# A change to a kernel

A Trainium2 kernel in raw Bass. Each change is traced through the code before it is run; then its result is given, and at the end why.

## The inputs

From the reference program:

~~~python
D_MODEL = 1024
BATCH = 1
SEQ = 512
DEPTH = 4
N_MIXERS = 4
EPS = 1e-6
CONV_WIDTH = 1024
CONV_K = 3
FOX_HEADS = 8
FOX_HEAD_DIM = 128
FOX_WIDTH = FOX_HEADS * FOX_HEAD_DIM
Q_BLOCK = 128
GDN_HEADS = 8
GDN_HEAD_DIM = 128
GDN_WIDTH = GDN_HEADS * GDN_HEAD_DIM
GDN_CONV_K = 4
GDN_CHUNK = 64
SWA_HEADS = 16
SWA_KV_HEADS = 4
SWA_GROUP = SWA_HEADS // SWA_KV_HEADS
SWA_HEAD_DIM = 64
SWA_WIDTH = SWA_HEADS * SWA_HEAD_DIM
SWA_KV_WIDTH = SWA_KV_HEADS * SWA_HEAD_DIM
WINDOW = 128
ROPE_THETA = 10000.0
N_CONV_LAYERS = (DEPTH + 3) // 4
N_FOX_LAYERS = (DEPTH + 2) // 4
N_GDN_LAYERS = (DEPTH + 1) // 4
N_SWA_LAYERS = DEPTH // 4
DEPTH_2 = 1
N_MEM = 256
SB_HEADS = 8
SB_HEAD_DIM = 64
SB_WIDTH = SB_HEADS * SB_HEAD_DIM
ML_HEADS = 4
ML_HEAD_DIM = 128
ML_WIDTH = ML_HEADS * ML_HEAD_DIM
ML_CONV = 4
ML_CHUNK = 128
XA_HEADS = 4
XA_HEAD_DIM = 128
XA_WIDTH = XA_HEADS * XA_HEAD_DIM
N_BRANCH = 3
D_FF = 2816
FF_CONV = 3
IN_TOTAL = sum(IN_SIZES)
_drawn_inputs = setup_inputs
def setup_inputs(seed=0):
    out = dict(first_inputs(seed))
    for name, value in second_inputs(seed + 1).items():
        if name != "x":
            out[name + "_2"] = value
    return out
def setup_inputs(seed=0):
    import zlib
    import numpy as np
    out = dict(_drawn_inputs(seed))
    spreads = {}
    factors = {'swa_sinks': 8.0,
     'g_mix_2': 4.313,
     'ml_conv_b_2': 64.0,
     'ml_b_i_2': 200.0,
     'ml_g_out_2': 34.358,
     'g_mem_2': 8.0,
     'xa_g_q_2': 8.0,
     'xa_g_k_2': 8.0,
     'g_ffn_2': 13.55,
     'ff_conv_b_2': 27.482}
    for name, (base, spread) in spreads.items():
        noise = np.random.default_rng([zlib.crc32(name.encode()), seed]).standard_normal(out[name].shape)
        drawn = base * np.exp(spread * noise) if base else spread * noise
        out[name] = __import__('jax').numpy.asarray(drawn.astype(out[name].dtype))
    for name, factor in factors.items():
        out[name] = (out[name] * factor).astype(out[name].dtype)
    return out
~~~

## The kernel

This version passes the check below. Parts that the changes do not touch are left out, as marked.

~~~python
from contextlib import ExitStack
import numpy as np
import concourse.bass as bass
from concourse import mybir
P = 128
T = 512
D = 1024
NT = T // P
ND = D // P
MEM = 256
FOX_H = GDN_H = 8
ML_H = XA_H = 4
SWA_H, SWA_KV = 16, 4
SB_H = 8
HD = 64
# ... lines 16 to 19 left out
KU = 8
RAW, SPLIT, BANKS = 3, 3, 3
def stream():
    units, tiles = [], {}
    def tile(weight, i, kc, cols, operand, tokens=T, k0=0, tag=None):
        tiles[tag or (weight, i)] = len(tiles)
        for k in range(0, kc, KU):
            n = min(KU, kc - k)
            units.append((weight, i, k0 + k, n, cols, operand, tokens, k == 0, k + n == kc, len(tiles) - 1))
    def residual(weight):
        for i in range(ND):
            tile(weight, i, ND, P, "y")
    for j in range(ND):
        for part in (1, 2, 0, 3):
# ... lines 34 to 37 left out
        for part in range(4):
# ... lines 39 to 43 left out
        for part in range(4):
# ... lines 45 to 47 left out
        tile("swa_w_in", i, ND, P, "xw3")
    for j in range(ND):
        tile("swa_w_in", j, ND, P, "xw3")
        tile("swa_w_in", 12 + j, ND, P, "xw3")
# ... lines 52 to 57 left out
        for part in range(4):
            tile("w_ml", part * ML_H + h, ND, P, "xw4")
    for j in range(SB_H // 2):
        for part in range(3):
# ... lines 62 to 81 left out
UNITS, TILES = stream()
# ... lines 83 to 88 left out
COL = {}
for _n, _k in COL_NAMES:
    COL[_n] = sum(k for _, k in COL_NAMES[:len(COL)])
NCOL = sum(k for _, k in COL_NAMES)
# ... lines 93 to 101 stand in the diff
    p, f = np.arange(P)[:, None], np.arange(P)[None, :]
    m = {"ident": p == f, "ones": p >= 0 * f, "mean_d": (p >= 0 * f) / D, "mean_h": (p >= 0 * f) / P,
         "upper_incl": f >= p, "upper": f > p, "neg_lower_incl": -1.0 * (f <= p), "neg_ones": -1.0 * (p >= 0 * f),
         "causal_add": np.where(f <= p, 0, NEG), "window_add": np.where(f > p, 0, NEG)}
    half = HD // 2
    rot = np.zeros((P, P))
    for o in range(P):
        lo = o % HD < half
        rot[o + half if lo else o - half, o] = -1.0 if lo else 1.0
    m["rot"] = rot
    for g in range(2):
        dup = 1.0 * (p == g * HD + f % HD)
# ... lines 114 to 123 left out
def inv_freq():
    half = HD // 2
    freq = (np.float32(10000.0) ** (-np.arange(half, dtype=np.float32) / np.float32(half))).astype(np.float32)
    return np.ascontiguousarray(freq[np.arange(P) % half][:, None])
def block_program(nc, a, out):
    f32, f32r, i32 = mybir.dt.float32, mybir.dt.float32r, mybir.dt.int32
    ALU, ACT, AX = mybir.AluOpType, mybir.ActivationFunctionType, mybir.AxisListType
    mult, add, sub, mx, mn = ALU.mult, ALU.add, ALU.subtract, ALU.max, ALU.min
    with ExitStack() as ctx:
        def sb(name, shape, dt=f32):
            return ctx.enter_context(nc.sbuf_tensor(name, shape, dt))
        sems = {}
        def s(name):
            if name not in sems:
                sems[name] = ctx.enter_context(nc.semaphore(name))
            return sems[name]
        x = sb("x", [P, ND, T])
        xw_hi, xw_lo = sb("xw_hi", [P, ND, T], f32r), sb("xw_lo", [P, ND, T], f32r)
        y_hi, y_lo = sb("y_hi", [P, 8, T], f32r), sb("y_lo", [P, 8, T], f32r)
# ... lines 143 to 146 left out
        w_hi, w_lo = sb("w_hi", [P, SPLIT, KU * P], f32r), sb("w_lo", [P, SPLIT, KU * P], f32r)
        rstd = sb("rstd", [P, T])
        cols, mats = sb("cols", [P, NCOL]), sb("mats", [P, len(MATS), P])
        rows = sb("rows", [8, len(ROW_NAMES)])
        freq, sinks = sb("freq", [P, 1]), sb("sinks", [P, SWA_H])
        v_tmp, sq = sb("v_tmp", [P, T]), sb("sq", [P, 3, T])
        ARENA = 12560
        arena = sb("arena", [P, ARENA])
        ps_lin = ctx.enter_context(nc.psum_tensor("ps_lin", [P, BANKS, T], f32))
        ps_att = ctx.enter_context(nc.psum_tensor("ps_att", [P, 4, T], f32))
        ps_aux = ctx.enter_context(nc.psum_tensor("ps_aux", [P, T], f32))
        operands = {"y": (y_hi, y_lo), "merged": (xw_hi, xw_lo), "u": (y_hi, y_lo)}
        def carve():
            at = [0]
            def take(*shape):
                n = int(np.prod(shape))
                view = arena[:, at[0]:at[0] + n]
                at[0] += n
                assert at[0] <= ARENA, at[0]
                if len(shape) == 2:
                    view = view.rearrange("p (a b) -> p a b", a=shape[0])
                if len(shape) == 3:
                    view = view.rearrange("p (a b c) -> p a b c", a=shape[0], b=shape[1])
                return view
# ... lines 171 to 173 left out
        def mat(name):
            return mats[:, MAT[name], :]
# ... lines 176 to 180 left out
        def blk(ap, i, n=1):
            return ap[:, i * P:(i + n) * P]
        FOX_HD = ML_HD = XA_HD = P
        GDN_SCALE = P ** -0.5
        SWA_BASE = [0, P, 0, 2 * P]
        MAGIC = 1.5 * 2.0 ** 23
        TWO_PI = [2 * np.pi, 6.28125, float(np.float32(0.0019350051879882812)), 2 * np.pi - 6.28125 - 0.0019350051879882812]
        PI_F = float(np.nextafter(np.float32(np.pi), np.float32(0)))
# ... lines 189 to 191 left out
        A = carve()
        conv = dict(c=A(T), u=A(2 + T), t=A(T), b=A(T), z=A(T), s=A(T))
        A = carve()
        fox = dict(q=A(2, T), k=A(2, T), v=A(2, T), z=A(2, T), L=A(NT, T), PT=A(NT, T), cb=A(T), vt=A(NT, P),
                   c=A(T), ab=A(T), r1=A(T), ones=A(T), st=A(3, NT))
        A = carve()
        gdn = dict(q=A(2, T), k=A(2, T), v=A(2, T), z=A(2, T), kb=A(T), qd=A(2, T), DT=A(T), LT=A(T), Tm=A(T), U=A(T),
                   QK=A(T), eG=A(2, T), kd=A(T), beta=A(T), g=A(T), u=A(3 + T), t=A(T), n=A(T),
                   S=A(P), cols=A(4, NT, 8), ea=A(1))
        gdn.update(be=gdn["kb"], el=gdn["qd"][:, 0, :], r1=gdn["DT"], r2=gdn["LT"], r3=gdn["kd"], ones=gdn["QK"],
# ... lines 202 to 210 stand in the diff
        kv_end = 2 * ND * MEM
        mem_k, mem_v = mk[:, 0:XA_H, :], mk[:, XA_H:2 * XA_H, :]
        A = carve()
        A(2 * XA_H * MEM)
        ml = dict(q=A(2, T), k=A(2, T), v=A(T), o=A(2, T), u=A(3 + T), t=A(T), m=A(T), nm=A(T), M=A(T), em=A(T),
                  rn=A(T), den=A(T), t2=A(T), ST=A(W4), vt=A(NT, P), gc=A(NT, 4))
        ml.update(g=ml["t2"], ones=ml["rn"], r1=ml["den"])
        A = carve()
# ... lines 219 to 223 left out
        A = carve()
        A(2 * XA_H * MEM)
        xa = dict(q=A(4, T), L=A(NT, MEM), PT=A(2, T), n=A(T), st=A(3, NT))
        mg = dict(m=A(ND, T), sg=A(2, T), t=A(T))
        A = carve()
        ff = dict(v=A(2 + T), g=A(2 + T), tv=A(T), tg=A(2, T), s=A(2, T))
        A = carve()
        A(2 * XA_H * MEM)
        xf = A(ND, T)
        def tile_of(weight, i):
            return TILES[(weight, i)]
        def bank_read(t):
            return s(f"evacuated{t % BANKS}")
        def reads(t):
            return t // BANKS + 1
        GDN_FILL = {"tok": 4, "squares": 4, "A": 5, "U0": 3}
        BRANCHES = ("w_sb_out_2", "w_ml_out_2", "w_xa_out_2")
        NORM_COL = [("norm_w", 0), ("norm_w", ND), ("norm_w", 2 * ND), ("norm_w", 3 * ND), ("g_mix_2", 0), ("g_ffn_2", 0)]
# ... lines 242 to 244 left out
        def _(sp):
            def weights(n):
                w, i, k0, kc, c = UNITS[n][:5]
                sp.dma_start(raw[:, n % RAW, 0:kc * c], a[w][i][:, k0 * c:(k0 + kc) * c]).then_inc(s(f"w_raw{n % RAW}"), 16)
# ... lines 249 to 266 left out
        def _(pool):
# ... lines 268 to 274 left out
        def _(dve):
            count = {}
            def made(name):
                count[name] = count.get(name, 0) + 1
                return count[name]
            def step(ins):
                ins.then_inc(s("dve_step"), 1)
                dve.wait_ge(s("dve_step"), made("dve_step"))
            def tt(o, p, q, op):
                return dve.tensor_tensor(o, p, q, op)
            def ts(o, p, a1, op0, a2=None, op1=None):
                return dve.tensor_scalar(o, p, a1, a2, op0, op1) if op1 else dve.tensor_scalar(o, p, a1, None, op0)
            def stt(o, p, sc, q, op0, op1):
                return dve.scalar_tensor_tensor(o, p, sc, q, op0, op1)
            lo_done = [0]
            def subtract(n):
                kc, c = UNITS[n][3], UNITS[n][4]
                dve.wait_ge(s("w_rounded"), n + 1)
                tt(w_lo[:, n % SPLIT, 0:kc * c], raw[:, n % RAW, 0:kc * c], w_hi[:, n % SPLIT, 0:kc * c].bitcast(f32), sub).then_inc(s("w_split"), 1)
                lo_done[0] = n + 1
            def weights(t):
                while lo_done[0] < min(LAST_UNIT[t] + SPLIT, len(UNITS)):
                    subtract(lo_done[0])
            def take(t, ahead=True):
                if ahead:
                    weights(t)
                assert lo_done[0] > LAST_UNIT[t]
                dve.wait_ge(s("unit_done"), LAST_UNIT[t] + 1)
                return ps_lin[:, t % BANKS, :], f"evacuated{t % BANKS}"
            def evac(t, dst, n=P, tokens=T, scale=None, ahead=True):
                ps, freed = take(t, ahead)
                tt(dst, ps[0:n, 0:tokens], (rstd if scale is None else scale)[0:n, 0:tokens], mult).then_inc(s(freed), 1)
                dve.wait_ge(s(freed), made(freed))
            def split(src, hi, lo, ready):
                step(dve.tensor_copy(hi, src))
                tt(lo, src, hi.bitcast(f32), sub).then_inc(s(ready), 1)
                dve.wait_ge(s(ready), made(ready))
            def normed(m, norm):
                name, base = NORM_COL[norm]
                ts(xw_hi[:, m, :], x[:, m, :], col(name, base + m), mult).then_inc(s("x_ready"), 1)
                dve.wait_ge(s("x_ready"), made("x_ready"))
                stt(xw_lo[:, m, :], x[:, m, :], col(name, base + m), xw_hi[:, m, :].bitcast(f32), mult, sub).then_inc(s("xw_ready"), 1)
                dve.wait_ge(s("xw_ready"), made("xw_ready"))
            def add_square(k, m):
                if k and m:
                    dve.wait_ge(s("sq_ready"), ND * k + m + 1)
                    tt(sq[:, 0, :], sq[:, 0, :], sq[:, 1 + m % 2, :], add).then_inc(s("sq_added"), 1)
                    dve.wait_ge(s("sq_added"), made("sq_added"))
            def residual(tiles, norm, beside=None):
                for m in range(ND):
                    ps, freed = take(tiles[m])
                    tt(x[:, m, :], x[:, m, :], ps, add).then_inc(s(freed), 1)
                    dve.wait_ge(s(freed), made(freed))
                    if norm is not None:
                        normed(m, norm)
                    if m and norm is not None:
                        add_square(norm if norm < 4 else 6, m - 1)
                    if beside:
                        beside(m)
                add_square(norm if norm < 4 else 6, ND - 1)
            def conv_taps(t, u, taps, weight, stride, j, bias=None, signal=None):
# ... lines 336 to 392 left out
                        step(dve.tensor_reduce(st[:, 0, i:i + 1], F["L"][:, i, 0:n], AX.X, mx))
# ... lines 394 to 409 left out
                        dve.tensor_copy(F["PT"][:, j, j * P:], ps_att[:, j, j * P:]).then_inc(s("fox_pt_dve"), 1)
# ... lines 411 to 576 left out
            def mem_normed(m):
                if m == 0:
                    dve.wait_ge(s("mem_sq"), 4)
                    for n in (4, 2, 1):
                        tt(mem_sq[:, 0:n * MEM], mem_sq[:, 0:n * MEM], mem_sq[:, n * MEM:2 * n * MEM], add).then_inc(s("mem_added"), 1)
# ... lines 582 to 601 stand in the diff
                for g in range(2):
                    dve.wait_ge(s("swa_kdup"), 2 * kt + g + 1)
                    step(tt(F["k"][:, 2 * kt + g, :], ps_att[:, 2 * g, :], F["cos"], mult))
                    step(tt(F["qr"], ps_att[:, 2 * g + 1, :], F["sin"], mult))
# ... lines 606 to 668 stand in the diff
                tt(x[:, m, :], x[:, m, :], ps, add).then_inc(s(freed), 1)
                dve.wait_ge(s(freed), made(freed))
                ts(xf[:, m, :], x[:, m, :], col("final_norm_w", m), mult).then_inc(s("x_ready"), 1)
                dve.wait_ge(s("x_ready"), made("x_ready"))
                if m:
                    add_square(4, m - 1)
            add_square(4, ND - 1)
            dve.wait_ge(s("rstd_mem"), 1)
            def memory(i):
                evac(tile_of("w_mem_kv_2", i), (mem_k if i < XA_H else mem_v)[:, i % XA_H, :], tokens=MEM, scale=rstd_mem)
# ... lines 679 to 761 left out
            def sb_sums(n):
                W = F["W"][n % 4]
# ... lines 764 to 783 left out
                dve.tensor_copy(v_tmp[:], ps_aux[:]).then_inc(s("head_out"), 1)
# ... lines 785 to 791 left out
            for n in range(SB_H):
                j, even = n // 2, n % 2 == 0
                more = j < SB_H // 2 - 1
                if more:
                    sb_tile(0 if even else 2, j + 1)
                if even:
# ... lines 798 to 800 left out
                    src = ps_aux[:].rearrange("p (b c) -> p b c", b=NT)
                    for half in range(2):
                        d = slice(half * HD, (half + 1) * HD)
                        dve.tensor_copy(F["vp"][:, half, :, d], src[:, :, d]).then_inc(s("sb_v"), 1)
# ... lines 805 to 818 left out
            def gate_in(n):
                evac(tile_of("w_gate", n), mg["sg"][:, n % 2, :])
            def gate_out(n):
                b, m = n // ND, n % ND
                dve.wait_ge(s("gate_tanh"), n + 1)
                ps, freed = take(tile_of(BRANCHES[b], m))
                dst = mg["m"][:, m, :] if b == 0 else mg["t"]
                stt(dst, mg["sg"][:, n % 2, :], 1.0, ps, add, mult).then_inc(s(freed), 1)
                dve.wait_ge(s(freed), made(freed))
                if b:
                    step(tt(mg["m"][:, m, :], mg["m"][:, m, :], mg["t"], add))
            def xa_norm_q(h):
                dve.wait_ge(s("xa_qrn"), h + 1)
                stt(F["q"][:, h, :], F["q"][:, h, :], col("xa_g_q_2"), F["n"], mult, mult).then_inc(s("xa_q"), 1)
                dve.wait_ge(s("xa_q"), made("xa_q"))
            xa_norm_q(0)
            for h in range(XA_H):
                st = F["st"]
                for g in range(2):
                    dve.wait_ge(s("sm_scores"), SCORES["xa"] + 2 * h + g + 1)
                    last = dve.tensor_reduce(st[:, 0, 2 * g:2 * g + 2], ps_att[:, g, :].rearrange("p (a b) -> p a b", a=2), AX.X, mx)
                step(last)
                ts(st[:, 0, :], st[:, 0, :], -(XA_HD ** -0.5), mult).then_inc(s("sm_max"), 1)
                dve.wait_ge(s("sm_max"), made("sm_max"))
# ... lines 843 to 845 left out
                dve.wait_ge(s("sm_exp"), SM["xa"] + h + 1)
                step(dve.reciprocal(st[:, 2, :], st[:, 1, :]))
                tt(F["L"], F["L"], st[:, 2, :].unsqueeze(2).to_broadcast([P, NT, MEM]), mult).then_inc(s("sm_p"), 1)
                dve.wait_ge(s("sm_p"), made("sm_p"))
# ... lines 850 to 852 left out
                    dve.tensor_copy(F["PT"][:, b, :], ps_att[:, 2 + b, :]).then_inc(s("xa_pt"), 1)
# ... lines 854 to 856 left out
                dve.wait_ge(s("sm_out"), 16 + h + 1)
                dve.tensor_copy(v_tmp[:], ps_aux[:]).then_inc(s("head_out"), 1)
                dve.wait_ge(s("head_out"), made("head_out"))
# ... lines 860 to 870 left out
            step(dve.memset(F["g"][:, 0:2], 0.0))
            dve.wait_ge(s("rstd_ready"), 7)
            def down(g):
                for m in range(ND):
                    ps, freed = take(TILES[("down", g, m)])
                    tt(x[:, m, :], x[:, m, :], ps, add).then_inc(s(freed), 1)
                    dve.wait_ge(s(freed), made(freed))
            for c in range(NF):
                evac(tile_of("w_up_2", c), F["v"][:, 2:2 + T])
                conv_taps(F["tv"], F["v"], 3, "ff_conv_w_2", 2 * NF, c, bias=col("ff_conv_b_2", c))
                evac(tile_of("w_up_2", NF + c), F["g"][:, 2:2 + T])
                conv_taps(F["tg"][:, c % 2, :], F["g"], 3, "ff_conv_w_2", 2 * NF, NF + c, bias=col("ff_conv_b_2", NF + c), signal="ff_gate")
                dve.wait_ge(s("ff_silu"), c + 1)
                step(tt(v_tmp[:], F["tv"], F["s"][:, c % 2, :], mult))
# ... lines 885 to 889 left out
        def _(act):
            count = {}
            def made(name):
                count[name] = count.get(name, 0) + 1
                return count[name]
# ... lines 895 to 897 left out
            def activation(o, i, func, **k):
                if func in table and table[func] != loaded[0]:
                    loaded[0] = table[func]
                    act.preload_act_table_set(loaded[0])
                return act.activation(o, i, func, **k)
            def use(func):
                if table[func] != loaded[0]:
                    loaded[0] = table[func]
                    act.preload_act_table_set(loaded[0])
            def step(ins):
                ins.then_inc(s("act_step"), 1)
                act.wait_ge(s("act_step"), made("act_step"))
# ... lines 910 to 1065 left out
            for r in range(GDN_H + 1):
# ... lines 1067 to 1078 left out
                    gdn_head(r - 1, fill)
                while done < 4 * ND:
                    fill(1)
                for _ in pieces:
# ... lines 1083 to 1111 stand in the diff
                    for pairs in range(2):
# ... lines 1113 to 1118 stand in the diff
            F = ml
            R4 = slice(0, 4)
            act.wait_ge(s("softplus_in"), 3)
            step(activation(F["em"][R4, :], F["r1"][R4, :], ACT.Abs))
            step(activation(F["em"][R4, :], F["em"][R4, :], ACT.Exp, scale=-1.0))
            activation(F["em"][R4, :], F["em"][R4, :], ACT.Ln, bias=1.0).then_inc(s("softplus_out"), 1)
            act.wait_ge(s("softplus_out"), made("softplus_out"))
            act.wait_ge(bank_read(tile_of("w_mem_kv_2", XA_H - 1)), reads(tile_of("w_mem_kv_2", XA_H - 1)))
            activation(sq[:, 0:2, :].rearrange("p a b -> p (a b)"), mem_k.rearrange("p a b -> p (a b)"), ACT.Square).then_inc(s("xa_ksq"), 1)
# ... lines 1128 to 1130 left out
            for r in range(ML_H + 1):
                h = r - 1
                for part in range(4):
                    if h >= 0:
                        if part == 0:
                            act.wait_ge(s("ml_bc"), h + 1)
                            activation(F["M"], ps_aux[:], ACT.Copy).then_inc(s("ml_M"), 1)
# ... lines 1138 to 1225 left out
        def _(pe):
            waited = {}
            def need(name, n):
                if n > waited.get(name, 0):
                    pe.wait_ge(s(name), n)
                    waited[name] = n
            at = [0, 0]
            y_layer = {"conv_w_out": 0, "fox_w_out": 1, "gdn_w_out": 2, "swa_w_out": 3}
            def project(chunks):
                for _ in range(chunks):
                    n, k = at
                    weight, i, k0, kc, c, operand, tokens, first, last, t = UNITS[n]
                    slot, bank, kk = n % SPLIT, t % BANKS, k0 + k
                    if k == 0:
                        need("w_split", n + 1)
                        if first and t >= BANKS:
                            need(f"evacuated{bank}", reads(t - BANKS))
                    if operand.startswith("xw"):
                        need("xw_ready", ND * int(operand[2:]) + kk + 1)
                        hi, lo = xw_hi[:, kk, :], xw_lo[:, kk, :]
                    elif operand == "mem":
                        need("mem_ready", kk + 1)
                        hi, lo = (z[:, (kk % 2) * MEM:(kk % 2 + 1) * MEM] for z in y_at(8 + kk // 2))
                    else:
                        base = {"w_ml_out_2": 4, "w_xa_out_2": 8}.get(operand, 0)
                        ready = {"w_sb_out_2": ("sb_y", kk + 1), "w_ml_out_2": ("ml_y", kk + 1), "w_xa_out_2": ("xa_y", kk + 1),
                                 "merged": ("merged", kk + 1), "u": ("u_ready", kk + 1)}.get(operand)
                        need(*(ready or ("y_ready", ND * y_layer[weight] + kk + 1)))
                        hi, lo = y_at((base + kk) % 12)
                    wh, wl = w_hi[:, slot, k * c:(k + 1) * c], w_lo[:, slot, k * c:(k + 1) * c]
                    o = ps_lin[0:c, bank, 0:tokens]
                    pe.matmul(o, wh, hi, start=first and k == 0, stop=False)
                    pe.matmul(o, wh, lo, start=False, stop=False)
                    ins = pe.matmul(o, wl, hi, start=False, stop=last and k == kc - 1)
# ... lines 1260 to 1265 stand in the diff
                    while at[0] < len(UNITS) and UNITS[at[0]][9] == t:
                        project(1)
            aux_reader = [("rstd_ready", 1)]
            def aux(reader, n):
                last, aux_reader[0] = aux_reader[0], (reader, n)
                return s(last[0]), last[1]
            def mm(o, l, r, start=True, stop=True):
                return pe.matmul(o, l, r, start=start, stop=stop)
            def tr(o, i, n=P):
                return pe.transpose(o, i, mat("ident")[0:n, 0:n])
            def spread(o, rws, n, h):
                return mm(o, mat("ident")[0:n, h:h + 1].to_broadcast([n, P]), rws[0:n, :])
            def sum_squares(k):
                pe.wait_ge(*aux("rstd_ready", k + 1))
                pe.wait_ge(s("sq_added"), (ND - 1) * k)
                mm(ps_aux[:], mat("mean_d"), sq[:, 0, :]).then_inc(s("ss_done"), 1)
# ... lines 1282 to 1286 left out
            def first_tile(t, k):
                need("w_split", t + 1)
                need("xw_ready", k + 1)
                wh, wl = w_hi[:, t, k * P:(k + 1) * P], w_lo[:, t, k * P:(k + 1) * P]
# ... lines 1291 to 1380 left out
            def gdn_head(h, fill):
                q_, k_, v_ = (F[n][:, h % 2, :] for n in "qkv")
                X, Y, Z, V = (ps_att[:, i, :] for i in range(4))
# ... lines 1384 to 1483 left out
            pe.wait_ge(*aux("rstd_mem", 1))
            pe.wait_ge(s("mem_added"), 3)
            mm(ps_aux[:, 0:MEM], mat("mean_d"), mem_sq[:, 0:MEM]).then_inc(s("mem_ss"), 1)
# ... lines 1487 to 1489 left out
            for kt in range(2):
                t = tile_of("swa_w_in", 8 + kt)
                pe.wait_ge(bank_read(t), reads(t))
                pe.wait_ge(s("gdn_o"), GDN_H)
                pe.wait_ge(s("gdn_nw"), GDN_H)
                pe.wait_ge(s("swa_k"), 2 * kt)
                for g in range(2):
                    mm(ps_att[:, 2 * g, :], mat(f"dup{g}"), F["q"])
                    mm(ps_att[:, 2 * g + 1, :], mat(f"duprot{g}"), F["q"]).then_inc(s("swa_kdup"), 1)
# ... lines 1499 to 1505 stand in the diff
                        last.then_inc(s("v_turned"), 1)
                tile()
            def swa_rotate(j):
# ... lines 1509 to 1557 stand in the diff
            sum_squares(5)
            tile(2)
            F = ml
            EARLY = 3
            tile(EARLY)
            pe.wait_ge(s("rows_ready"), 2)
            pe.wait_ge(*aux("columns", 2))
# ... lines 1565 to 1569 left out
            for g in range(2):
                mm(ps_att[:, g, :], mat("mean_h"), sq[:, g, :]).then_inc(s("xa_kss"), 1)
            pe.wait_ge(bank_read(tile_of("w_mem_kv_2", 2 * XA_H - 1)), reads(tile_of("w_mem_kv_2", 2 * XA_H - 1)))
            pe.wait_ge(bank_read(tile_of("w_mem_kv_2", 2 * XA_H - 2)), reads(tile_of("w_mem_kv_2", 2 * XA_H - 2)))
# ... lines 1574 to 1648 left out
            for n in range(SB_H):
                j, even = n // 2, n % 2 == 0
                more = j < SB_H // 2 - 1
# ... lines 1652 to 1654 left out
                if even:
# ... lines 1656 to 1661 left out
                    last.then_inc(s("v_turned"), 1)
# ... lines 1663 to 1668 left out
            def xa_squares(h):
                pe.wait_ge(*aux("xa_qrn", h + 1))
                pe.wait_ge(s("xa_qsq"), h + 1)
                mm(ps_aux[:], mat("mean_h"), sq[:, h % 3, :]).then_inc(s("xa_qss"), 1)
            xa_squares(0)
            tile()
            for h in range(XA_H):
                pe.wait_ge(s("xa_q"), h + 1)
                for i in range(NT):
                    last = mm(ps_att[:, i // 2, (i % 2) * MEM:(i % 2 + 1) * MEM], blk(F["q"][:, h, :], i), mem_k[:, h, :])
                    if i % 2:
                        last.then_inc(s("sm_scores"), 1)
# ... lines 1681 to 1687 stand in the diff
                        last = tr(blk(ps_att[:, 2 + b, :], i), F["L"][:, i, b * P:(b + 1) * P])
                    last.then_inc(s("sm_turned"), 1)
                tile(2)
                pe.wait_ge(s("xa_pt"), 2 * (h + 1))
                pe.wait_ge(*aux("head_out", h + 21))
                for b in range(2):
                    last = mm(ps_aux[:], blk(mem_v[:, h, :], b), F["PT"][:, b, :], not b, bool(b))
                last.then_inc(s("sm_out"), 1)
# ... lines 1696 to 1706 left out
def kernel(**inputs):
# ... lines 1708 to 1710 left out
    fox, gdn, win = i["fox_w_in"][0], i["gdn_w_in"][0], i["w_in_2"][0]
    at = np.cumsum([0, 512, 512, 512, 512, 512, 512, 512, 4, 4, 512, 3072])
# ... lines 1713 to 1736 left out
~~~

## The check

Each version is built for the chip and then run in the instruction-level simulator with its race detector on. The run must end, and the outputs must be finite and agree with the reference within bounds. A version can fail by a data race, a semaphore race, a deadlock, NaN or inf, wrong values, a read of memory that it has not written, or a refusal by the build. The simulator fills memory that was never written with NaN and refuses most reads of bytes that still belong to an earlier tile. The race detector takes semaphore waits and drains, with what follows from them, as order. Queue order serves between TensorE's matmuls and transposes, except in the row-tile case below; on another engine it does not order a compute instruction's write after an earlier compute instruction's read, whatever the distance. It also counts as data races, when nothing orders them, two engines on one PSUM bank and 32-partition quadrant, reads included; two matmuls from different row tiles of one tiling mode into one bank and quadrant; and two Pool instructions in which different Q7 cores both read or both write the same 16 partitions, the cores being counted from each operand's start partition. A wait on an engine's compute instruction covers its earlier compute instructions. Most reads of SBUF or PSUM bytes last written under another tensor's name are refused, padding included.

## Change 1, to the kernel above

~~~diff
--- before.py
+++ after.py
@@ -93,9 +93,10 @@
 ROW_NAMES = ["fox_b_f", "gdn_a_log", "gdn_dt_bias", "ml_b_i_2", "ml_b_f_2"]
 SM = {"fox": 0, "swa": 32, "xa": 48}
 SCORES = {"fox": 0, "swa": 32, "xa": 64}
+SCALED = {"fox": 0, "swa": 32, "xa": 40}
 VT = {"fox": 0, "swa": 8, "xa": 10, "ml": 12, "sb": 16}
 MATS = ["ident", "ones", "mean_d", "mean_h", "upper_incl", "upper", "neg_lower_incl", "neg_ones",
-        "causal_add", "window_add", "rot"] + [f"dup{g}" for g in range(2)] + [f"duprot{g}" for g in range(2)] \
+        "window_add", "causal_add", "rot"] + [f"dup{g}" for g in range(2)] + [f"duprot{g}" for g in range(2)] \
     + ["before", "pairs0", "pairs12", "pairs34", "pairs56"]
 MAT = {n: i for i, n in enumerate(MATS)}
 def constants():
@@ -202,9 +203,9 @@
                    nwT=gdn["LT"], vn=gdn["Tm"], X=[None] + [spare[:, i, :] for i in range(6)], kbg=spare[:, 6, :], vb=spare[:, 7, :])
         mem_sq = arena[:, 0:ND * MEM]
         A = carve()
-        swa = dict(k=A(4, T), vp=A(4, 2, NT * P), cos=A(T), sin=A(T), q=A(T), qr=A(T), z=A(2, T), L0=A(NT, 2 * P),
+        swa = dict(k=A(4, T), v=A(2, T), cos=A(T), sin=A(T), q=A(T), qr=A(T), z=A(3, T), L=[A(NT, 2 * P) for _ in range(3)],
                    PT=A(2, 2 * NT - 1, P), st=A(8, NT), s2=v_tmp[:])
-        swa["L"] = [swa["L0"], sq[:, 1:3, :].rearrange("p a (b c) -> p (a b) c", b=2)]
+        swa["L"].append(sq[:, 1:3, :].rearrange("p a (b c) -> p (a b) c", b=2))
         A = carve()
         mk = A(2 * ND, MEM)
         memx = spare[:, 4:8, :].rearrange("p a (c t) -> p (a c) t", t=MEM)
@@ -582,20 +583,33 @@
                         dve.wait_ge(s("mem_added"), made("mem_added"))
                 step(ts(memv[0][:, m, :], memx[:, m, :], col("g_mem_2", m), mult))
                 stt(memv[1][:, m, :], memx[:, m, :], col("g_mem_2", m), memv[0][:, m, :].bitcast(f32), mult, sub).then_inc(s("mem_ready"), 1)
-            residual([tile_of("gdn_w_out", m) for m in range(ND)], 3, mem_normed)
+            def swa_angles():
+                F = swa
+                pos, ang, kk, rr = F["q"], F["qr"], F["s2"], F["sin"]
+                dve.wait_ge(s("pos_in"), 16)
+                step(dve.tensor_copy(ang, pos.bitcast(i32)))
+                step(ts(ang, ang, freq[:], mult))
+                yield
+                step(ts(kk, ang, 1.0 / TWO_PI[0], mult, MAGIC, add))
+                step(ts(kk, kk, -MAGIC, add))
+                for part in TWO_PI[1:]:
+                    yield
+                    step(stt(ang, kk, -part, ang, mult, add))
+                yield
+                ts(rr, ang, PI_F, mn, -PI_F, mx).then_inc(s("swa_angle"), 1)
+                dve.wait_ge(s("swa_angle"), made("swa_angle"))
+            angles = swa_angles()
+            def beside(m):
+                mem_normed(m)
+                if m:
+                    next(angles, None)
+            residual([tile_of("gdn_w_out", m) for m in range(ND)], 3, beside)
+            for _ in angles:
+                pass
             F = swa
+            for L in F["L"]:
+                step(dve.memset(L[:, 0, 0:P], 0.0))
             dve.wait_ge(s("rstd_ready"), 4)
-            dve.wait_ge(s("pos_in"), 16)
-            pos, ang, kk, rr = F["q"], F["qr"], F["s2"], F["sin"]
-            step(dve.tensor_copy(ang, pos.bitcast(i32)))
-            step(ts(ang, ang, freq[:], mult))
-            step(ts(kk, ang, 1.0 / TWO_PI[0], mult, MAGIC, add))
-            step(ts(kk, kk, -MAGIC, add))
-            for part in TWO_PI[1:]:
-                step(stt(ang, kk, -part, ang, mult, add))
-            ts(rr, ang, PI_F, mn, -PI_F, mx).then_inc(s("swa_angle"), 1)
-            dve.wait_ge(s("swa_angle"), made("swa_angle"))
-            step(dve.memset(F["vp"].rearrange("p a b c -> p (a b c)"), 0.0))
             dve.wait_ge(s("swa_sin"), 2)
             for kt in range(2):
                 evac(tile_of("swa_w_in", 8 + kt), F["q"], )
@@ -606,63 +620,69 @@
                     tt(F["k"][:, 2 * kt + g, :], F["k"][:, 2 * kt + g, :], F["qr"], add).then_inc(s("swa_k"), 1)
                     dve.wait_ge(s("swa_k"), made("swa_k"))
             for vt in range(2):
+                if vt:
+                    dve.wait_ge(s("v_turned"), VT["swa"] + vt)
                 evac(tile_of("swa_w_in", 10 + vt), F["q"])
-                dve.wait_ge(s("v_turned"), VT["swa"] + vt + 1)
-                for g in range(2):
-                    src = ps_aux[:].rearrange("p (b c) -> p b c", b=NT)[:, :, g * HD:(g + 1) * HD]
-                    for half in range(2):
-                        dst = F["vp"][:, 2 * vt + g, half, :].rearrange("p (b c) -> p b c", b=NT)
-                        dve.tensor_copy(dst[:, :, half * HD:(half + 1) * HD], src).then_inc(s("swa_v"), 1)
-                        dve.wait_ge(s("swa_v"), made("swa_v"))
-            for half in range(2):
-                step(dve.memset(F["L"][half][:, 0, 0:P], 0.0))
+            step(tt(F["cos"], F["cos"], rstd[:], mult))
+            step(tt(F["sin"], F["sin"], rstd[:], mult))
+            dve.wait_ge(s("v_turned"), VT["swa"] + 2)
+            def swa_query(j):
+                ps, _ = take(tile_of("swa_w_in", j))
+                tt(F["q"], ps, F["cos"], mult).then_inc(s("swa_qcos"), 1)
+                dve.wait_ge(s("swa_qcos"), j + 1)
             def swa_rope(j):
                 dve.wait_ge(s("swa_qrot"), j + 1)
-                step(tt(F["q"], F["qr"], F["cos"], mult))
                 step(tt(F["s2"], ps_aux[:], F["sin"], mult))
                 tt(F["q"], F["q"], F["s2"], add).then_inc(s("swa_q"), 1)
                 dve.wait_ge(s("swa_q"), made("swa_q"))
+            def swa_masked(j, half):
+                n, L, st = 2 * j + half, F["L"][2 * half + j % 2], F["st"][:, 4 * half:4 * half + 4, :]
+                masks = mats[:, MAT["window_add"]:MAT["window_add"] + 2, :].rearrange("p a b -> p (a b)")
+                if j > 1:
+                    dve.wait_ge(s("sm_turned"), SCORES["swa"] + 4 * (j - 1))
+                dve.wait_ge(s("sm_scores"), SCORES["swa"] + 4 * j + half + 1)
+                stt(L[:, 0, P:], ps_att[:, 2 * half, 0:P], HD ** -0.5, mat("causal_add"), mult, add)
+                stt(L[:, 1, :], ps_att[:, 2 * half, P:3 * P], HD ** -0.5, masks, mult, add)
+                dve.wait_ge(s("sm_scores"), SCORES["swa"] + 4 * j + 2 + half + 1)
+                step(stt(L[:, 2:4, :], ps_att[:, 2 * half + 1, :].rearrange("p (a b) -> p a b", a=2), HD ** -0.5,
+                         masks.unsqueeze(1).to_broadcast([P, 2, 2 * P]), mult, add))
+                dve.tensor_reduce(st[:, 0, 0:1], L[:, 0, P:], AX.X, mx)
+                step(dve.tensor_reduce(st[:, 0, 1:], L[:, 1:, :], AX.X, mx))
+                ts(st[:, 0, :], st[:, 0, :], sinks[:, n:n + 1], mx, -1.0, mult).then_inc(s("sm_max"), 1)
+                dve.wait_ge(s("sm_max"), made("sm_max"))
+            def swa_sums(j, half):
+                st = F["st"][:, 4 * half:4 * half + 4, :]
+                dve.wait_ge(s("sm_exp"), SM["swa"] + 2 * j + half + 1)
+                step(tt(st[:, 1, :], st[:, 1, :], st[:, 2, :], add))
+                dve.reciprocal(st[:, 3, :], st[:, 1, :]).then_inc(s("swa_recip"), 1)
+                dve.wait_ge(s("swa_recip"), made("swa_recip"))
+                if half == 0:
+                    L = F["L"][j % 2]
+                    tt(L, L, st[:, 3, :].unsqueeze(2).to_broadcast([P, NT, 2 * P]), mult).then_inc(s("sm_p"), 1)
+                    dve.wait_ge(s("sm_p"), made("sm_p"))
             def swa_out(j):
                 dve.wait_ge(s("sm_out"), 8 + j + 1)
                 dve.wait_ge(s("z_silu"), j + 25)
-                tt(v_tmp[:], ps_aux[:], F["z"][:, j % 2, :], mult).then_inc(s("head_out"), 1)
+                tt(v_tmp[:], ps_aux[:], F["z"][:, j % 3, :], mult).then_inc(s("head_out"), 1)
                 dve.wait_ge(s("head_out"), made("head_out"))
                 split(v_tmp[:], y_hi[:, j, :], y_lo[:, j, :], "y_ready")
-            evac(tile_of("swa_w_in", 0), F["qr"])
+            swa_query(0)
             swa_rope(0)
             evac(tile_of("swa_w_in", 12), F["z"][:, 0, :])
             for j in range(ND):
                 for half in range(2):
-                    n, L, st = 2 * j + half, F["L"][half], F["st"][:, 4 * half:4 * half + 4, :]
-                    if j:
-                        dve.wait_ge(s("sm_turned"), SCORES["swa"] + 2 * (n - 1))
-                    for i in range(NT):
-                        dve.wait_ge(s("sm_scores"), SCORES["swa"] + 2 * n + i // 2 + 1)
-                        ps, base = ps_att[:, 2 * half + i // 2, :], SWA_BASE[i]
-                        if i:
-                            stt(L[:, i, 0:P], ps[:, base:base + P], HD ** -0.5, mat("window_add"), mult, add)
-                            base += P
-                        last = stt(L[:, i, P:2 * P], ps[:, base:base + P], HD ** -0.5, mat("causal_add"), mult, add)
-                    step(last)
-                    dve.tensor_reduce(st[:, 0, 0:1], L[:, 0, P:], AX.X, mx)
-                    step(dve.tensor_reduce(st[:, 0, 1:], L[:, 1:, :], AX.X, mx))
-                    ts(st[:, 0, :], st[:, 0, :], sinks[:, n:n + 1], mx, -1.0, mult).then_inc(s("sm_max"), 1)
-                    dve.wait_ge(s("sm_max"), made("sm_max"))
-                if j:
-                    swa_out(j - 1)
+                    swa_masked(j, half)
+                if j > 1:
+                    swa_out(j - 2)
                 if j < ND - 1:
-                    evac(tile_of("swa_w_in", j + 1), F["qr"])
-                for half in range(2):
-                    n, L, st = 2 * j + half, F["L"][half], F["st"][:, 4 * half:4 * half + 4, :]
-                    dve.wait_ge(s("sm_exp"), SM["swa"] + n + 1)
-                    step(tt(st[:, 1, :], st[:, 1, :], st[:, 2, :], add))
-                    step(dve.reciprocal(st[:, 3, :], st[:, 1, :]))
-                    tt(L, L, st[:, 3, :].unsqueeze(2).to_broadcast([P, NT, 2 * P]), mult).then_inc(s("sm_p"), 1)
-                    dve.wait_ge(s("sm_p"), made("sm_p"))
-                    if j < ND - 1 and half == 0:
-                        swa_rope(j + 1)
+                    swa_query(j + 1)
+                swa_sums(j, 0)
+                swa_sums(j, 1)
                 if j < ND - 1:
-                    evac(tile_of("swa_w_in", 13 + j), F["z"][:, (j + 1) % 2, :])
+                    swa_rope(j + 1)
+                    evac(tile_of("swa_w_in", 13 + j), F["z"][:, (j + 1) % 3, :])
+            weights(tile_of("swa_w_out", 0))
+            swa_out(ND - 2)
             swa_out(ND - 1)
             for m in range(ND):
                 ps, freed = take(tile_of("swa_w_out", m))
@@ -1083,29 +1103,29 @@
                     pass
             act.dma_start(memx.rearrange("p a b -> p (a b)"), a["mem"]).then_inc(s("mem_in"), 16)
             gdn_rms(GDN_H - 1)
+            act.dma_start(swa["q"].bitcast(i32), a["positions"]).then_inc(s("pos_in"), 16)
             act.wait_ge(s("mem_in"), 16)
             for m in range(4):
                 act.activation(mem_sq[:, m * T:(m + 1) * T], memx[:, 2 * m:2 * m + 2, :].rearrange("p a b -> p (a b)"), ACT.Square).then_inc(s("mem_sq"), 1)
             norm([tile_of("gdn_w_out", m) for m in range(ND)])
             F = swa
-            act.dma_start(F["q"].bitcast(i32), a["positions"]).then_inc(s("pos_in"), 16)
             act.wait_ge(s("swa_angle"), 1)
             step(activation(F["cos"], F["sin"], ACT.Abs))
             activation(F["cos"], F["cos"], ACT.Sin, scale=-1.0, bias=float(np.pi / 2)).then_inc(s("swa_sin"), 1)
             act.wait_ge(s("swa_sin"), made("swa_sin"))
             activation(F["sin"], F["sin"], ACT.Sin).then_inc(s("swa_sin"), 1)
-            act.wait_ge(s("swa_sin"), made("swa_sin"))
-            for j in range(ND):
+            for vt in range(2):
+                act.wait_ge(s("v_turned"), VT["swa"] + vt + 1)
+                activation(F["v"][:, vt, :], ps_aux[:], ACT.Copy).then_inc(s("swa_v"), 1)
+            def swa_raw(j):
+                t = tile_of("swa_w_in", j)
+                act.wait_ge(s("swa_qcos"), j + 1)
+                activation(F["qr"], ps_lin[:, t % BANKS, :], ACT.Copy).then_inc(bank_read(t), 1)
+            def swa_silu(j):
+                use(ACT.Silu)
                 act.wait_ge(bank_read(tile_of("swa_w_in", 12 + j)), reads(tile_of("swa_w_in", 12 + j)))
-                activation(F["z"][:, j % 2, :], F["z"][:, j % 2, :], ACT.Silu).then_inc(s("z_silu"), 1)
-                act.wait_ge(s("z_silu"), made("z_silu"))
-                for half in range(2):
-                    n, L, st = 2 * j + half, F["L"][half], F["st"][:, 4 * half:4 * half + 4, :]
-                    act.wait_ge(s("sm_max"), SM["swa"] + n + 1)
-                    activation(L[:, 0, P:], L[:, 0, P:], ACT.Exp, bias=st[:, 0, 0:1], accum_out=st[:, 1, 0:1])
-                    for i in range(1, NT):
-                        activation(L[:, i, :], L[:, i, :], ACT.Exp, bias=st[:, 0, i:i + 1], accum_out=st[:, 1, i:i + 1])
-                    activation(st[:, 2, :], st[:, 0, :], ACT.Exp, bias=sinks[:, n:n + 1]).then_inc(s("sm_exp"), 1)
+                activation(F["z"][:, j % 3, :], F["z"][:, j % 3, :], ACT.Silu).then_inc(s("z_silu"), 1)
+            def swa_turned(j):
                 if j:
                     act.wait_ge(s("sm_out"), 8 + j)
                 for half in range(2):
@@ -1113,6 +1133,30 @@
                         act.wait_ge(s("sm_turned"), SCORES["swa"] + 2 * (2 * j + half) + pairs + 1)
                         b0, nb = (0, 3) if pairs == 0 else (3, 4)
                         activation(F["PT"][:, half, b0:b0 + nb, :].rearrange("p b c -> p (b c)"), ps_att[:, 2 * half + pairs, 0:nb * P], ACT.Copy).then_inc(s("swa_pt"), 1)
+            swa_raw(0)
+            swa_silu(0)
+            for j in range(ND):
+                use(ACT.Exp)
+                for half in range(2):
+                    n, L, st = 2 * j + half, F["L"][2 * half + j % 2], F["st"][:, 4 * half:4 * half + 4, :]
+                    act.wait_ge(s("sm_max"), SM["swa"] + n + 1)
+                    activation(L[:, 0, P:], L[:, 0, P:], ACT.Exp, bias=st[:, 0, 0:1], accum_out=st[:, 1, 0:1])
+                    for i in range(1, NT):
+                        activation(L[:, i, :], L[:, i, :], ACT.Exp, bias=st[:, 0, i:i + 1], accum_out=st[:, 1, i:i + 1])
+                    activation(st[:, 2, :], st[:, 0, :], ACT.Exp, bias=sinks[:, n:n + 1]).then_inc(s("sm_exp"), 1)
+                if j < ND - 1:
+                    swa_raw(j + 1)
+                if j:
+                    swa_turned(j - 1)
+                L, st = F["L"][2 + j % 2], F["st"][:, 4:8, :]
+                act.wait_ge(s("swa_recip"), 2 * j + 2)
+                activation(L[:, 0, P:], L[:, 0, P:], ACT.Copy, scale=st[:, 3, 0:1])
+                for i in range(1, NT):
+                    last = activation(L[:, i, :], L[:, i, :], ACT.Copy, scale=st[:, 3, i:i + 1])
+                last.then_inc(s("swa_p1"), 1)
+                if j < ND - 1:
+                    swa_silu(j + 1)
+            swa_turned(ND - 1)
             act.wait_ge(s("swa_pt"), 4 * ND)
             norm([tile_of("swa_w_out", m) for m in range(ND)])
             norm()
@@ -1260,6 +1304,24 @@
                     if k == kc - 1:
                         ins.then_inc(s("unit_done"), 1)
                     at[:] = (n, k + 1) if k < kc - 1 else (n + 1, 0)
+            def three(k0, k1):
+                n0 = at[0]
+                for k in range(k0, k1):
+                    for n in range(n0, n0 + BANKS):
+                        weight, i, _, kc, c, operand, tokens, first, last, t = UNITS[n]
+                        if k == 0:
+                            need("w_split", n + 1)
+                            need(f"evacuated{t % BANKS}", reads(t - BANKS))
+                        need("y_ready", ND * y_layer[weight] + k + 1)
+                        wh, wl = w_hi[:, n % SPLIT, k * c:(k + 1) * c], w_lo[:, n % SPLIT, k * c:(k + 1) * c]
+                        o = ps_lin[0:c, t % BANKS, 0:tokens]
+                        pe.matmul(o, wh, y_hi[:, k, :], start=k == 0, stop=False)
+                        pe.matmul(o, wh, y_lo[:, k, :], start=False, stop=False)
+                        ins = pe.matmul(o, wl, y_hi[:, k, :], start=False, stop=k == kc - 1)
+                        if k == kc - 1:
+                            ins.then_inc(s("unit_done"), 1)
+                if k1 == ND:
+                    at[:] = (n0 + BANKS, 0)
             def tile(n=1):
                 for _ in range(n):
                     t = UNITS[at[0]][9]
@@ -1499,7 +1561,7 @@
                 tile()
             for vt in range(2):
                 pe.wait_ge(bank_read(tile_of("swa_w_in", 10 + vt)), reads(tile_of("swa_w_in", 10 + vt)))
-                pe.wait_ge(*aux("swa_v", 4 * (vt + 1)))
+                pe.wait_ge(*aux("swa_v", vt + 1))
                 for i in range(NT):
                     last = tr(blk(ps_aux, i), blk(F["q"], i))
                     if i == NT - 1:
@@ -1509,49 +1571,67 @@
                 pe.wait_ge(bank_read(tile_of("swa_w_in", j)), reads(tile_of("swa_w_in", j)))
                 pe.wait_ge(*aux("swa_q", j + 1))
                 mm(ps_aux[:], mat("rot"), F["qr"]).then_inc(s("swa_qrot"), 1)
+            def swa_scores(j):
+                pe.wait_ge(s("swa_q"), j + 1)
+                if j:
+                    pe.wait_ge(s("swa_pt"), 4 * (j - 1))
+                else:
+                    pe.wait_ge(s("swa_k"), 4)
+                for i in range(NT):
+                    lo = max(0, i - 1)
+                    for half in range(2):
+                        d = slice(half * HD, (half + 1) * HD)
+                        last = mm(ps_att[:, 2 * half + i // 2, SWA_BASE[i]:SWA_BASE[i] + (i + 1 - lo) * P],
+                                  blk(F["q"][d, :], i), F["k"][d, j // 2, lo * P:(i + 1) * P])
+                        if i % 2:
+                            last.then_inc(s("sm_scores"), 1)
+            def swa_turn(j, more):
+                pe.wait_ge(s("sm_max"), SM["swa"] + min(2 * j + 4, 2 * ND))
+                for half in range(2):
+                    if half:
+                        pe.wait_ge(s("swa_p1"), j + 1)
+                    else:
+                        pe.wait_ge(s("sm_p"), SCALED["swa"] + j + 1)
+                    for i in range(NT):
+                        ps, base = ps_att[:, 2 * half + i // 2, :], SWA_BASE[i]
+                        for part in range(0 if i else 1, 2):
+                            last = tr(ps[:, base:base + P], F["L"][2 * half + j % 2][:, i, part * P:(part + 1) * P])
+                            if i % 2 and part:
+                                last.then_inc(s("sm_turned"), 1)
+                            base += P
             def swa_pv(j):
                 pe.wait_ge(*aux("head_out", j + 9))
                 pe.wait_ge(s("swa_pt"), 4 * (j + 1))
                 for i in range(NT):
-                    steps = [(half, b) for half in range(2) for b in ((i - 1, i) if i else (0,))]
-                    for k, (half, b) in enumerate(steps):
+                    blocks = (i - 1, i) if i else (0,)
+                    for k, b in enumerate(blocks):
                         piece = 0 if i == 0 else 2 * i - 1 + (b == i)
-                        last = mm(blk(ps_aux, i), blk(F["vp"][:, j // 2, half, :], b), F["PT"][:, half, piece, :], k == 0, k == len(steps) - 1)
-                        if i == NT - 1 and k == len(steps) - 1:
-                            last.then_inc(s("sm_out"), 1)
+                        kv = b * P + j // 2 % 2 * HD
+                        for half in range(2):
+                            last = mm(ps_aux[half * HD:(half + 1) * HD, i * P:(i + 1) * P], F["v"][:, j // 4, kv:kv + HD], F["PT"][:, half, piece, :],
+                                      k == 0, k == len(blocks) - 1)
+                last.then_inc(s("sm_out"), 1)
             swa_rotate(0)
+            tile()
             for j in range(ND):
-                pe.wait_ge(s("swa_q"), j + 1)
-                for half in range(2):
-                    d = slice(half * HD, (half + 1) * HD)
-                    kj = F["k"][d, j // 2, :]
-                    if j:
-                        pe.wait_ge(s("swa_pt"), 2 * (2 * (j - 1) + half + 1))
-                    else:
-                        pe.wait_ge(s("swa_k"), 4)
-                    for i in range(NT):
-                        lo = max(0, i - 1)
-                        last = mm(ps_att[:, 2 * half + i // 2, SWA_BASE[i]:SWA_BASE[i] + (i + 1 - lo) * P], blk(F["q"][d, :], i), kj[:, lo * P:(i + 1) * P])
-                        if i % 2:
-                            last.then_inc(s("sm_scores"), 1)
+                swa_scores(j)
+                if j < ND - 1:
+                    tile()
+                if j:
+                    swa_turn(j - 1, True)
+                if j < ND - 1:
+                    project(ND // 2)
+                    swa_rotate(j + 1)
+                    project(ND // 2)
                 if j:
                     swa_pv(j - 1)
-                if j < ND - 1:
-                    tile()
-                for half in range(2):
-                    pe.wait_ge(s("sm_p"), SM["swa"] + 2 * j + half + 1)
-                    for i in range(NT):
-                        ps, base = ps_att[:, 2 * half + i // 2, :], SWA_BASE[i]
-                        for part in range(0 if i else 1, 2):
-                            last = tr(ps[:, base:base + P], F["L"][half][:, i, part * P:(part + 1) * P])
-                            if i % 2 and part:
-                                last.then_inc(s("sm_turned"), 1)
-                            base += P
-                    if j < ND - 1 and half == 0:
-                        swa_rotate(j + 1)
-                        tile()
+            three(0, 5)
+            swa_turn(ND - 1, False)
+            three(5, 6)
             swa_pv(ND - 1)
-            tile(ND)
+            three(6, 7)
+            three(7, ND)
+            tile(ND - BANKS)
             tile(2)
             sum_squares(4)
             tile(ND - 2)
@@ -1681,7 +1761,7 @@
                 if h < XA_H - 1:
                     xa_squares(h + 1)
                 tile(2)
-                pe.wait_ge(s("sm_p"), SM["xa"] + h + 1)
+                pe.wait_ge(s("sm_p"), SCALED["xa"] + h + 1)
                 pe.wait_ge(s("xa_pt"), 2 * h)
                 for b in range(2):
                     for i in range(NT):
~~~

### Trace

1. Hunks in order.
 - Constants: `SCALED` added; `MATS` puts `window_add` before `causal_add`.
 - Carve: `swa` loses `vp` and gains `v` (2,T), `z` (3,T) and four `L` tiles, the fourth in `sq[:, 1:3, :]`.
 - DVE, angles: spread over the gdn residual as a generator; the `L` memsets move up.
 - DVE, attention: `v` leaves DVE, `cos` and `sin` absorb `rstd`; `swa_query`, `swa_masked`, `swa_sums`; `swa_out` lags two trips.
 - ACT: positions DMA earlier; copies `v`; `swa_raw` copies the query tile and increments `evacuated{bank}`; scales half 1 (`swa_p1`).
 - PE: `three`, `swa_scores`, `swa_turn`, column-tiled `swa_pv`; xa waits on `SCALED["xa"]`.

2. Space. k 2048, v 1024, cos 512, sin 512, q 512, qr 512, z 1536, L 3072, PT 1792, st 32: 11552 words against `ARENA = 12560`. It fits. q sits at 4096, which is gdn's `kb`; sin at 3584, gdn's odd z; qr at 4608, gdn's `qd`. `mem_sq` ends at 2048, clear of all three.

3. Do the early angle writes hit live gdn data? `beside(m)` runs after `take(tiles[m])` has waited on `unit_done` for gdn_w_out, whose matmuls need every gdn `y_ready`, so sin and qr are dead by then. The positions DMA follows `gdn_rms(GDN_H - 1)`; that function's waits and the last reader of `kb` are left out, so nothing is claimed there. `L[3]` is memset at sq[:,1,0:128], after `add_square(3, ND-1)` has waited on `sq_added`.

4. Masks and scores. SWA_BASE = [0,128,0,256]: bank 2*half holds i=0 at 0:128 and i=1 at 128:384; the next bank holds i=2 and i=3 as 256 each. `P:3P` with `masks` (window, causal) fits i=1, and `a=2` fits i=2,3. PE increments `sm_scores` in the order half 0, half 1 at i=1, then again at i=3; the DVE waits 32+4j+half+1 and 32+4j+2+half+1 match. Eight trips end at 64, equal to `SCORES["xa"]`. Row tiles 0 and 64 write banks {0,1} and {2,3}, never one bank together.

5. Probabilities. `sm_p` now gets one increment per j: 32 to 40, so xa starts at 40 and `SCALED` agrees. `swa_recip` is 2j+2 after half 1, what ACT waits for. For `L` reuse, j waits on `sm_turned` 32+4(j-1), which covers trip j-2, the last user of that tile.

6. `swa_pv`: for j=5, v slot 1, g=0, key block b at b*128, matching transposed tokens by two kv heads. Outputs go to partitions 0:64 and 64:128 of `ps_aux` with K=128. A start clears bits for its bank and its quadrants only, as the Trainium skill states of PSUM, so the halves do not disturb each other, and each i closes before the next opens.

7. Deadlock by `aux`? At j=1 `swa_pv(0)` waits for `swa_q` 3. DVE's `swa_rope(2)` needs exp of j=1 and `swa_rotate(2)`, which PE issued before `swa_pv(0)`. `swa_rotate(3)` waits for `head_out` 9, given by `swa_out(0)` in DVE trip 2. No cycle. `three(0,5)` needs y up to index 4 and three split units; `weights(tile_of("swa_w_out", 0))` splits those before `swa_out(6)`, and `three(6,7)` then finds y6.

8. `qr`: `swa_raw(j+1)` waits for `swa_qcos` j+2, issued after `swa_rope(j)` waited for `swa_qrot`, so the rotation has read qr. DVE's product and ACT's copy from one ps_lin bank are ordered by `swa_qcos`.

9. Who counts the bank releases? `evac` and the residuals use `then_inc(s(freed), 1)` then `dve.wait_ge(s(freed), made(freed))`. `made` is DVE's own count: `count[name] = count.get(name, 0) + 1`. For query tiles the old version used `evac(tile_of("swa_w_in", j+1), F["qr"])`, advancing both semaphore and count. Now `swa_query` has `ps, _ = take(...)`, no `made`, while ACT does `.then_inc(bank_read(t), 1)`. The semaphore rises, the DVE count does not.

10. Numbers. Let query 0 be tile t0. Stream order gives query j at t0+2j and z at t0+2j+1, so eight queries cover banks t0, t0+2, t0+1, ... mod 3, leaving the three DVE counts 3, 3 and 2 behind. Other engines use the absolute `reads(t) = t // BANKS + 1`, still correct because each tile is released once; neither PE nor ACT is misled.

11. First trip with the lag: z tile t0+3 shares bank t0%3. DVE's wait asks for one less than its own increment produces, a value ACT already reached at t0. It no longer waits for the evacuation. Here the reader is ACT, under `reads(tile_of("swa_w_in", 12 + j))`, so the weak wait is harmless for z.

12. After swa it is not harmless. In the swa_w_out loop: `tt(x[:, m, :], x[:, m, :], ps, add).then_inc(s(freed), 1)`, `dve.wait_ge(s(freed), made(freed))`, then `ts(xf[:, m, :], x[:, m, :], ...)`. PE admitted the tile only after `evacuated` held reads(t)-1, and the DVE wait asks reads(t)-2 or reads(t)-3 at most. It passes before the add has finished. `ts` then reads x[:, m, :] just written on the same queue with no effective wait. The Trainium skill says of VectorE that the DRAIN after every op does not make a same-engine read-after-write safe; here a wait or an explicit drain is needed.

13. Does another wait stand between? From the add to `ts` at m=0 there is nothing else: `add_square` comes later. No printed line adds to the count for the query tiles, and all of `made`, `take`, `evac`, `swa_query` and the loop are printed. The same lag follows every later `evac` and `residual`.

14. Could it be a semaphore race instead? ACT's and DVE's increments of one bank are ordered by PE's `need(f"evacuated{bank}", ...)`, and each lagging wait is met by a definite earlier increment. The defect is the lost order between two DVE accesses to x.

15. Weighing: positions into `kb` rests on unseen waits and looks ordered. The stale count is certain on every schedule and first bites at x[:, 0, :] in the swa_w_out loop. The forecast is a data race on x between the residual add and the `xf` scaling.

Verdict before the run: it fails with a data race (chance of passing: 12 in 100).

### Result

The version deadlocked.

~~~text
DeadlockException: Deadlock detected!
simulate(): machine quiescent with 42 timeline(s) still parked — deadlock:
  core 0 I-1153: parked on SemWait { wait: SyncWait { sync_type: semaphore, id: 118, ant_name: Some("unit_done"), wait_mode: sem_ge_imm, wait_value: Some(144), wait_reg: None }, receive_overhead_ns: 35 }
  core 0 I-14625: parked on SemWait { wait: SyncWait { sync_type: semaphore, id: 124, ant_name: Some("y_ready"), wait_mode: sem_ge_imm, wait_value: Some(30), wait_reg: None }, receive_overhead_ns: 29 }
  core 0 I-359: parked on SemWait { wait: SyncWait { sync_type: semaphore, id: 111, ant_name: Some("w_split"), wait_mode: sem_ge_imm, wait_value: Some(146), wait_reg: None }, receive_overhead_ns: 0 }
[cut]
~~~

## Trying a fix

The cut message shows `y_ready` 30, which is `ND * 3 + 5 + 1`: PE asks for y 5 of swa_w_out. The old loop ran 14 tiles, q1 to z7; the change keeps 14 but adds `tile()` after `swa_rotate(0)`. The second `project(ND // 2)` of j=6 thus reaches chunk 5 of swa_w_out 0. `swa_out(5)` stands in DVE trip 7 behind `swa_masked(7, half)`, whose `swa_scores(7)` PE issues later: a cycle. `unit_done` 144 and `w_split` 146 likely belong to the weight feeders behind unit 143. A repair must start `three` at swa_w_out 0, so the added `tile()` goes. Steps 9 to 14 hold a second fault: `swa_query` never counts its bank, so later DVE waits are short; calling `made` there mends all.

~~~diff
--- before.py
+++ after.py
@@ -628,5 +628,6 @@
             dve.wait_ge(s("v_turned"), VT["swa"] + 2)
             def swa_query(j):
-                ps, _ = take(tile_of("swa_w_in", j))
+                ps, freed = take(tile_of("swa_w_in", j))
+                made(freed)
                 tt(F["q"], ps, F["cos"], mult).then_inc(s("swa_qcos"), 1)
                 dve.wait_ge(s("swa_qcos"), j + 1)
@@ -1613,5 +1614,4 @@
                 last.then_inc(s("sm_out"), 1)
             swa_rotate(0)
-            tile()
             for j in range(ND):
                 swa_scores(j)
~~~

The loop then ends on z7, `three` takes swa_w_out 0 to 2, and 14 + 3 + 5 tiles equal the old 22. The weight splits reach 146, enough for all three units. The extra `made` brings each DVE bank wait to its own increment; PE has already waited for ACT's release, so no new cycle is seen. Remaining risk: the early positions DMA into `kb`, whose last gdn reader is left out, and the buffers reused by the lagged stages. Chance of passing: 74 in 100.

The patched version passed the check.

The pass confirms that the cycle is gone and that no second fault shows; it was not run on a chip. The patch cures both faults and gives up only the one tile taken early; `three` and the lagged stages stay. The `made(freed)` hunk was not tested alone. Waiting for `reads(t)` at every DVE wait on a bank that it has just released, `gate_out` and `down` included, would mend the short waits as well. The try's reading of `unit_done` and `w_split` rests on left-out lines, as its "likely" says.

## Why change 1 failed

The deciding rule comes from the code: in one in-order queue, a wait must not stand ahead of an instruction that its own supplier needs. Before the change the tile calls stopped at z7 inside the loop, and `tile(ND)` for `swa_w_out` came after the last `swa_pv`. A chip would hang too: the Trainium skill names unsatisfiable semaphore waits as a usual cause of hangs.

The second fault has its own rule: a wait for at least a count orders an instruction only when the count includes that instruction's increment, or one that is ordered after the instruction has finished. While `evac` took the query tiles, DVE's count included every release.

The trace in hindsight. Step 7 went wrong. It says "No cycle" after following `aux` and `head_out`, but takes for granted that `project` in trip j works on z of j+1. The added `tile()` was never counted. Its sentence on `three` rests on the same alignment: one tile ahead, `three` would start at `swa_w_out` tile 1 and need tile 3 split, which `weights(tile_of("swa_w_out", 0))` does not reach. The removed PE lines, two `tile()` for each of seven trips and then `tile(ND)`, set against 16 query and gate tiles, show that q0 and z0 were already taken.

Step 10's counts of 3, 3 and 2 stand, and so does the weakened wait in step 12. The stale count is certain, as step 15 says, but its forecast of a data race as the outcome fails: the deadlock in trip 6 comes before the residual loop, so that race was not run.

To carry over. When a change adds or moves calls that consume a fixed stream in order, count them against the stream to the last trip, and check that no chunk is pulled ahead of an instruction on the same queue on which its operand depends, be it directly or through another engine.
